# A change to a kernel

A Trainium2 kernel in raw Bass. Each change is traced through the code before it is run; then its result is given, and at the end why.

## The inputs

From the reference program:

~~~python
D_MODEL = 2048
BATCH = 1
SEQ = 256
DEPTH = 1
DEC_BATCH = 8
DEC_SEQ = 1
PAST_LEN = 2048
PAGE_SIZE = 128
D_MIX = D_MODEL
D_HGRN = D_MIX // 2
HGRN_DK = 128
HGRN_DV = 128
HGRN_HEADS = D_HGRN // HGRN_DV
D_FORGET = HGRN_HEADS * HGRN_DK
D_POOL = D_MIX - D_HGRN
POOL_WINDOWS = (2, 4, 8, 16)
N_POOL = len(POOL_WINDOWS)
D_PG = D_POOL // N_POOL
POOL_BUF = max(POOL_WINDOWS) - 1
D_IN = 2 * D_FORGET + 2 * D_HGRN + D_POOL
D_FF = -(-(8 * D_MODEL) // (3 * 256)) * 256
PLE_DIM = 256
CHUNK = 16
EPS = 1e-6
kernel_name = "hymba_hgrn2_multiscale_pool_decoder"
_drawn_inputs = setup_inputs
def setup_inputs(seed: int = 0) -> dict:
    key = jax.random.key(seed)
    ks = jax.random.split(key, 20)
    f32 = jnp.float32
    def nrm(k, shape, scale):
        return jax.random.normal(k, shape, f32) * scale
    def gain(k, shape):
        return 1.0 + 0.02 * jax.random.normal(k, shape, f32)
    return {
        'x_prompt': nrm(ks[0], (BATCH, SEQ, D_MODEL), 1.0),
        'x_sample': nrm(ks[1], (DEC_BATCH, DEC_SEQ, D_MODEL), 1.0),
        'state_hgrn': nrm(ks[2], (DEPTH, DEC_BATCH, HGRN_HEADS, HGRN_DK, HGRN_DV), 0.5),
        'state_pool': nrm(ks[3], (DEPTH, DEC_BATCH, POOL_BUF, D_POOL), 1.0),
        'p_prompt': nrm(ks[4], (DEPTH, BATCH, SEQ, PLE_DIM), 1.0),
        'p_sample': nrm(ks[5], (DEPTH, DEC_BATCH, DEC_SEQ, PLE_DIM), 1.0),
        'g_mix': gain(ks[6], (DEPTH, D_MODEL)),
        'w_in': nrm(ks[7], (DEPTH, D_MODEL, D_IN), D_MODEL ** -0.5),
        'lb_logits': nrm(ks[8], (DEPTH, D_FORGET), 0.5),
        'g_head': gain(ks[9], (DEPTH, HGRN_DV)),
        'w_pool': nrm(ks[10], (DEPTH, N_POOL, D_PG, D_PG), D_PG ** -0.5),
        'pool_scale': gain(ks[11], (DEPTH, D_POOL)),
        'w_out': nrm(ks[12], (DEPTH, D_MIX, D_MODEL), D_MIX ** -0.5),
        'g_ffn': gain(ks[13], (DEPTH, D_MODEL)),
        'w_gate_up': nrm(ks[14], (DEPTH, D_MODEL, 2 * D_FF), D_MODEL ** -0.5),
        'w_down': nrm(ks[15], (DEPTH, D_FF, D_MODEL), D_FF ** -0.5),
        'w_ple': nrm(ks[16], (DEPTH, PLE_DIM, D_MODEL), PLE_DIM ** -0.5),
        'g_ple': gain(ks[17], (DEPTH, D_MODEL)),
        'w_ple_gate': nrm(ks[18], (DEPTH, D_MODEL, D_MODEL), D_MODEL ** -0.5),
        'g_final': gain(ks[19], (D_MODEL,)),
    }
def setup_inputs(seed=0):
    import zlib
    import numpy as np
    out = dict(_drawn_inputs(seed))
    spreads = {}
    factors = {'g_head': 7.106, 'pool_scale': 5.444, 'g_ffn': 4.746, 'g_ple': 7.438, 'g_final': 2.91}
    for name, (base, spread) in spreads.items():
        noise = np.random.default_rng([zlib.crc32(name.encode()), seed]).standard_normal(out[name].shape)
        drawn = base * np.exp(spread * noise) if base else spread * noise
        out[name] = __import__('jax').numpy.asarray(drawn.astype(out[name].dtype))
    for name, factor in factors.items():
        out[name] = (out[name] * factor).astype(out[name].dtype)
    return out
~~~

## The kernel

This version passes the check below. Parts that the changes do not touch are left out, as marked.

~~~python
from contextlib import ExitStack
import numpy as np
import concourse.bass as bass
from concourse import mybir
ALU = mybir.AluOpType
ACT = mybir.ActivationFunctionType
F32 = mybir.dt.float32
F16 = mybir.dt.float16
U8 = mybir.dt.uint8
P = 128
D = 2048
KT = D // P
# ... lines 13 to 25 left out
LEVELS = 8
COLS = 512
BLOCK_KT = 2
TPG = COLS // P
# ... lines 30 to 43 left out
VEC_AT = {}
# ... lines 45 to 94 left out
for _ in range(OUT_GROUPS - 1):
    S_OUT_O.append(Stage(S_OUT_O[-1] if S_OUT_O else S_IN, 1, 4))
S_POOL = Stage(S_OUT_O[-1], 1, 2, closed=True)
S_OUT_O.append(Stage(S_POOL, 1, 4))
for _ in range(OUT_GROUPS):
    S_OUT_P.append(Stage(S_OUT_P[-1] if S_OUT_P else S_OUT_O[-1], 1, 4))
# ... lines 101 to 109 left out
IN_HALF = (0, 0, 0, 1, 1, 1, 0, 1, 0, 1)
IN_GATED = (0, 1, 3, 4, 6, 7)
# ... lines 112 to 180 left out
MASKS = P + 2 * (P - 2)
# ... lines 182 to 187 left out
def build(nc, io):
    with ExitStack() as ctx:
# ... lines 190 to 226 left out
        masks_f = big[:, 5 * D:5 * D + MASKS]
# ... lines 228 to 253 left out
        ident = sb("ident", [P, P])
        ones = sb("ones", [P, P])
        ident16 = sb("ident16", [P, P], F16)
        masks = sb("masks", [P, MASKS], U8)
# ... lines 258 to 295 left out
        id_in, c_in, v_in, p_in, buf_in = sem("id_in"), sem("c_in"), sem("v_in"), sem("p_in"), sem("buf_in")
# ... lines 297 to 301 left out
        x_blk_in, masks_ready, x_ready = sem("x_blk_in"), sem("masks_ready"), sem("x_ready")
# ... lines 303 to 329 left out
        w_in, w_out, w_ple, w_down, w_gate = (rows(io[n]) for n in ("w_in", "w_out", "w_ple", "w_down", "w_ple_gate"))
        w_gu = io["w_gate_up"].rearrange("o (k p) (s n) -> p (o k) s n", p=P, s=2)
        w_pool = io["w_pool"].rearrange("o g (k p) n -> p (o g) k n", p=P)
        block = ctx.enter_context(nc.Block())
        @block.sync
        def _(sp):
# ... lines 336 to 341 left out
                    dst = dst.rearrange("p (k s n) -> p k s n", k=BLOCK_KT, s=2)
                    for half in range(2):
                        sp.dma_start(dst[:, :, half, :], src[:, :, half, :]).then_inc(landed[s], 16)
                    return
                if len(src.shape) == 3:
                    dst = dst.rearrange("p (k n) -> p k n", k=src.shape[1])
                elif len(src.shape) == 4:
                    dst = dst.rearrange("p (g k n) -> p g k n", g=src.shape[1], k=src.shape[2])
                sp.dma_start(dst, src).then_inc(landed[s], 16)
            def std(w):
                return lambda i, j: w[:, 2 * j:2 * j + 2, bass.ds(i * COLS, COLS)]
            def one_tile(w):
                return lambda i, j: w[:, 8 * (j % 2):8 * (j % 2) + 8, (i * TPG + j // 2) * P:(i * TPG + j // 2 + 1) * P]
            def gate_up(i, j):
                return w_gu[:, 2 * j:2 * j + 2, :, bass.ds(i * 256, 256)]
            sp.dma_start(x_tok[:, 0, :], io["x_prompt"][0, 0:P, :]).then_inc(x_in[0], 16)
            sp.dma_start(x_tok[:, 1, :], io["x_prompt"][0, P:SEQ, :]).then_inc(x_in[1], 16)
            for i in range(S_IN.groups):
                for j in range(8):
                    load(S_IN, i, j, std(w_in)(IN_COLS[i], j), first=i == 0 and j < RAW_SLOTS)
            for i, st in enumerate(S_OUT_O):
                if i == OUT_GROUPS - 1:
                    for j in range(2):
                        load(S_POOL, 0, j, w_pool[:, 2 * j:2 * j + 2, :, :])
                for j in range(4):
                    load(st, 0, j, std(w_out)(i, j))
            for i, st in enumerate(S_OUT_P):
                for j in range(4):
                    load(st, 0, j, std(w_out)(i, 4 + j))
            for j in range(4):
                load(S_PLE, 0, j, w_ple[:, :, j * COLS:(j + 1) * COLS])
            with sp.Fori(0, S_FFN.groups) as i:
                for j in range(8):
                    load(S_FFN, i, j, gate_up(i, j))
            with sp.Fori(0, S_DOWN.groups) as i:
                for j in range(S_DOWN.bpg):
                    load(S_DOWN, i, j, std(w_down)(i, j))
            for j in range(8):
                load(S_GATE, 0, j, std(w_gate)(0, j))
            with sp.Fori(1, S_GATE.groups - 1) as i:
                for j in range(8):
                    load(S_GATE, i, j, std(w_gate)(i, j))
            for j in range(8):
                load(S_GATE, S_GATE.groups - 1, j, one_tile(w_gate)(S_GATE.groups - 1, j))
            for n, cols in enumerate((slice(0, Y_CUT), slice(Y_CUT, D))):
                sp.wait_ge(y_scaled_dve, n + 1)
                if n == 1:
                    sp.wait_ge(drained["dve"], drain_of("yp_3_0")[1])
                sp.dma_start(io["y_prompt"][0, 0:P, cols], y_tok[:, 0, cols]).then_inc(stored, 16)
            sp.wait_ge(y_scaled_dve, 3)
            sp.wait_ge(drained["act"], drain_of("yq_3")[1])
            sp.dma_start(io["y_sample"][:, 0, :].rearrange("b (c d) -> b c d", c=4), y_smp.rearrange("b (c d) -> b c d", c=4))\
                .then_inc(stored, 16)
            sp.wait_ge(stored, 16 * 5)
            sp.wait_ge(buf_stored, 16 * 3)
            sp.wait_ge(sf_out, 16 * QUADS)
            sp.wait_ge(state_out[0], 16 * PAIRS)
            sp.wait_ge(state_out[1], 16 * PAIRS)
        @block.gpsimd
        def _(pool):
            def load_state(h):
                pool.dma_start(state[:, h % 2, :, :], io["state_hgrn"][0, :, h, :, :].rearrange("b d v -> d b v"))\
                    .then_inc(state_in[h % 2], 16)
            for name, n in VEC_ROWS:
                at = VEC_AT[name][0]
                src = io[name].rearrange("a (k p) -> (a k) p", p=P) if name != "g_final" else \
# ... lines 408 to 414 stand in the diff
            pool.dma_start(ple_smp, io["p_sample"][0, :, 0, :]).then_inc(p_in, 16)
            pool.wait_ge(lo_done, 8)
            load_state(0)
            load_state(1)
            pool.wait_ge(drained["dve"], drain_of(f"n1_{KT - 1}")[1])
            pool.dma_start(buf_tok, io["state_pool"][0].rearrange("b j c -> (b j) c")).then_inc(buf_in, 16)
            pool.dma_start(io["new_pool_sample"][0, :, 0:POOL_BUF - 1, :], io["state_pool"][0, :, 1:POOL_BUF, :])\
                .then_inc(buf_stored, 16)
            nc.gpsimd.memset(scores[:, 0:2], 0.0)
            nc.gpsimd.memset(kv_wide[0], 0.0)
            for n in range(2):
                last = nc.gpsimd.memset(win[n][:, :, 0:WPAD], 0.0)
            last.then_inc(zero_ready, 1)
            pool.wait_ge(masks_ready, 1)
            def x_blocks(ns):
                for n in ns:
                    m, q = n // 4, n % 4
                    pool.wait_ge(lo_done, X_LOAD_AT + AHEAD + 2 * n // 3)
                    src = io["x_prompt"][0, 32 * m:32 * m + 32, :].rearrange("r (k q f) -> r k q f", q=4, f=32)
                    pool.dma_start(x_blk[32 * q:32 * q + 32, :, 32 * m:32 * m + 32], src[:, :, q, :]).then_inc(x_blk_in, 16)
            x_blocks(range(X_FIRST))
            for p in range(PAIRS):
                for h in (2 * p, 2 * p + 1):
                    pool.wait_ge(drained["dve"], drain_of(f"ou_{p}_3")[1])
                    pool.dma_start(io["new_hgrn_sample"][0, :, h, :, :].rearrange("b d v -> d b v"),
                                   state[:, h % 2, :, :]).then_inc(state_out[h % 2], 16)
                if p == 0:
                    x_blocks(range(X_FIRST, 4 * (SEQ // 32)))
                if p + 1 < PAIRS:
                    for h in (2 * p + 2, 2 * p + 3):
                        pool.wait_ge(s_lo_ready, h - 1)
                        pool.wait_ge(state_out[h % 2], 16 * (p + 1))
                        load_state(h)
                if p == 1:
                    pool.wait_ge(job_done, job_value("sb"))
                    nc.gpsimd.memset(kv_wide[1], 0.0).then_inc(zero_ready, 1)
            pool.wait_ge(drained["act"], drain_of("ut_1")[1])
            pool.dma_start(io["new_pool_prompt"][0, 0, :, :], u_last[0:POOL_BUF, :]).then_inc(buf_stored, 16)
            pool.dma_start(io["new_pool_sample"][0, :, POOL_BUF - 1, :], u_last[POOL_BUF:, :]).then_inc(buf_stored, 16)
            for k in range(1, KT, 2):
                pool.wait_ge(n_hi_ready, KT + k + 1)
                pool.wait_ge(xn_ready, X_SCALED + k + 1)
                nc.gpsimd.tensor_tensor(n_lo[:, k, :], ntmp(k), n_hi[:, k, :], ALU.subtract).then_inc(n_odd, 1)
        @block.scalar
        def _(act):
            def split(st, i, j):
                act.wait_ge(landed[st.raw_slot(j)], 16 * st.landed(i, j))
                b = st.block(i, j)
                if not (isinstance(b, int) and b < HL_SLOTS):
                    act.wait_ge(used, b - st.hl_before(i, j) + 1)
                nc.scalar.activation(hi[:, st.hl_slot(j), :], raw[:, st.raw_slot(j), :], ACT.Copy,
                                     scale=WSCALE).then_inc(hi_done, 1)
            def gates(st, i, ns, c, j=0, reuse=False):
                for n in ns:
                    if reuse:
                        act.wait_ge(acc_free, st.tile(i, n) - (TPG - 1))
                    wait_tile(act, st, i, n, j)
                    if st is S_IN and IN_KIND[i] == "f":
                        head, tail, smp = pieces(gate_t[:, n, :])
                        nc.scalar.activation(head, acc[:, n, 0:P], ACT.Sigmoid, scale=c)
                        nc.scalar.activation(backwards(tail), acc[:, n, P:SEQ], ACT.Sigmoid, scale=c)
                        nc.scalar.activation(smp, acc[:, n, SEQ:TOK], ACT.Sigmoid, scale=c).then_inc(gate_ready, 1)
                        continue
                    nc.scalar.activation(gate_t[:, n, :], acc[:, n, 0:TOK], ACT.Sigmoid, scale=c).then_inc(gate_ready, 1)
            def group(st, i, evac, nxt=None, between=None, done=AHEAD, late=0):
                for j in range(done, st.bpg):
# ... lines 481 to 494 left out
            act.dma_start(ident[:], io["c_ident"]).then_inc(id_in, 16)
            act.dma_start(x_smp, io["x_sample"][:, 0, :]).then_inc(x_in[2], 16)
# ... lines 497 to 543 left out
            def pack_keys(c, l):
                if l == 0:
                    act.wait_ge(acc_free, TPG * (3 * c + 2))
                    if c:
                        wait_job(f"lv_{c - 1}_{LEVELS - 2}")
# ... lines 549 to 557 left out
            def quad_part(c, r):
# ... lines 559 to 585 left out
                elif r == 22:
# ... lines 587 to 592 left out
                    act.dma_start(io["new_hgrn_prompt"][0, 0, 4 * c:4 * c + 4].rearrange("h d v -> d h v"), s_final[:])\
# ... lines 594 to 704 left out
            for n, cols in enumerate((slice(0, Y_CUT), slice(Y_CUT, Y_LATE))):
# ... lines 706 to 713 left out
                act.dma_start(io["y_prompt"][0, P:SEQ, cols], y_tok[:, 1, cols]).then_inc(stored, 16)
# ... lines 715 to 717 left out
        def _(dve):
            links = [0]
            stt, ts, tt = nc.vector.scalar_tensor_tensor, nc.vector.tensor_scalar, nc.vector.tensor_tensor
            def link(ins):
                if isinstance(ins, str):
                    dve.wait_ge(drained["dve"], drain_of(ins)[1])
                    return
                links[0] += 1
                ins.then_inc(chain, 1)
                dve.wait_ge(chain, links[0])
# ... lines 728 to 744 left out
            def newton(r, v, tmp):
                link(stt(tmp, r, -0.5, r, ALU.mult, ALU.mult))
                link(tt(tmp, tmp, v, ALU.mult))
                return stt(r, tmp, 1.5, r, ALU.add, ALU.mult)
            def token_rstd(name, n):
                ts(ss[:, 0:2], bank(name)[:, 0:2], 1.0 / D, EPS, ALU.mult, ALU.add)
                link(drain(ts(ss[0:NSAMP, 2:3], bank(name)[0:NSAMP, 2:3], 1.0 / D, EPS, ALU.mult, ALU.add), name))
# ... lines 752 to 754 left out
            def rstd_row(name, n):
                link(drain(ts(h_sq, bank(name)[:, 0:TOK], 1.0 / D, EPS, ALU.mult, ALU.add), name))
                nc.vector.reciprocal(rstd_bc, h_sq).then_inc(mean_ready, 1)
                dve.wait_ge(rstd_ready, n)
                return newton(rstd_bc, h_sq, tg32[:, 0, :])
            def drain(ins, name):
                ins.then_inc(drained["dve"], 1)
                return name
            def bank(name):
                return wrk[:, JOB[name] % JOB_BANKS, :]
            nc.vector.memset(idle16, 0.0).then_inc(idle_ready, 1)
            nc.vector.memset(ones[:], 1.0)
            nc.vector.memset(ss[:], 1.0)
            nc.vector.memset(ss10, 1.0).then_inc(const_ready, 1)
            dve.wait_ge(const_ready, 1)
            def half_squares(a):
                dve.wait_ge(x_in[a], 16)
                x = x_tok[:, a, HALF_D:]
                link(nc.vector.tensor_tensor_reduce(junk[:, HALF_D:], x, x, 1.0, 0.0, ALU.mult, ALU.add, sq_dve[:, a:a + 1]))
            half_squares(0)
            wait_job("xs")
            x_s = h_all[:, :, SEQ:TOK]
            link(drain(nc.vector.tensor_copy(x_s, bank("xs")[:, 0:KT * NSAMP].rearrange("p (k b) -> p k b", b=NSAMP)), "xs"))
            link(tt(xs_sq, x_s, x_s, ALU.mult))
            nc.vector.reduce_sum(xs_ssq, xs_sq.rearrange("p k b -> p b k"), axis=mybir.AxisListType.X).then_inc(xq_ready, 1)
            half_squares(1)
            wait_job("xq")
            drain(ts(ss10[:, 2:], bank("xq")[:, 0:NSAMP], 1.0 / D, EPS, ALU.mult, ALU.add), "xq")
            dve.wait_ge(sq_ready, 2)
            link(tt(ss10[:, 0:2], sq_act, sq_dve, ALU.add))
            link(ts(ss10[:, 0:2], ss10[:, 0:2], 1.0 / D, EPS, ALU.mult, ALU.add))
            dve.wait_ge(drained["dve"], drain_of("xq")[1])
            nc.vector.reciprocal(rs10, ss10).then_inc(mean_ready, 1)
            wait_job("vec")
            drain(nc.vector.tensor_copy(vec[:], bank("vec")[:, 0:NVEC]), "vec")
            dve.wait_ge(drained["dve"], drain_of("vec")[1])
            def v(name):
                at, n = VEC_AT[name]
                return vec[:, at:at + n]
            ts(gm8[:], v("g_mix"), NSCALE, None, ALU.mult).then_inc(const_ready, 1)
            dve.wait_ge(const_ready, 2)
            link(tt(xs_n, x_s, gm8[:].unsqueeze(2).to_broadcast([P, KT, NSAMP]), ALU.mult))
            dve.wait_ge(rstd_ready, 1)
            newton(rs10, ss10, nt10).then_inc(rs0_ready, 1)
            dve.wait_ge(rs0_ready, 1)
            def x_scaled(a, c):
                cols = slice(c * COLS, (c + 1) * COLS)
                ts(xn_tok[:, a, cols], x_tok[:, a, cols], rs10[:, a:a + 1], None, ALU.mult).then_inc(xn_ready, 1)
            def vectors():
                ts(gf8[:], v("g_ffn"), NSCALE, None, ALU.mult)
                ts(gh8[:], v("g_head"), NSCALE, None, ALU.mult)
                ts(ps8[:], v("pool_scale"), NSCALE * C_N, None, ALU.mult)
                tt(lbt[:, 0, :], v("lb_logits"), v("lb_logits"), ALU.subtract).then_inc(const_ready, 1)
            x_scaled(0, 0)
            tt(xs_n, xs_n, rs10[:, 2:].unsqueeze(1).to_broadcast([P, KT, NSAMP]), ALU.mult).then_inc(xs_ready, 1)
            split(S_IN, 0, 0)
            dve.wait_ge(ns_hi, 1)
            tt(n_lo[:, :, SEQ:TOK], xs_n, n_hi[:, :, SEQ:TOK], ALU.subtract).then_inc(ns_ready, 1)
            for k in range(KT):
                if k in EARLY_SPLITS:
                    split(S_IN, 0, EARLY_SPLITS.index(k) + 1)
                if k in (1, 3, 5):
                    x_scaled(0, k // 2 + 1)
                if k == VEC_K:
                    vectors()
                dve.wait_ge(n_hi_ready, k + 1)
                drain(stt(n_lo[:, k, 0:SEQ], bank(f"n1_{k}")[:, 0:SEQ], gm8[:, k:k + 1], n_hi[:, k, 0:SEQ],
# ... lines 822 to 830 stand in the diff
                link(ts(lbt[:, 3, :], lbt[:, 0, :], -1.0, 1.0, ALU.mult, ALU.add))
                link(ts(nomlb[:], lbt[:, 3, :], -1.0, None, ALU.mult))
            def ple_tokens():
                for k in range(2):
                    wait_job(f"pt_{k}")
                    link(ts(pt_hi[:, k, :], bank(f"pt_{k}")[:, 0:TOK], NSCALE, None, ALU.mult))
                    drain(stt(pt_lo[:, k, :], bank(f"pt_{k}")[:, 0:TOK], NSCALE, pt_hi[:, k, :],
                              ALU.mult, ALU.subtract), f"pt_{k}")
            def one(x, i, n=0):
                return x[:, bass.ds(i * TPG + n, 1)]
            def tile_of(x, i, n):
                return one(x, i, n).rearrange("p a t -> p (a t)")
            def evict_in(i):
                if i not in IN_GATED:
                    return
                gate0, at = IN_GATED.index(i) * TPG, TPG * IN_HALF[i]
                for n in range(TPG):
                    dve.wait_ge(gate_ready, gate0 + n + 1)
                    k = at + n
                    if IN_KIND[i] == "f":
                        ts(f_all[:, k, :], gate_t[:, n, :], lbt[:, 3, k:k + 1], lbt[:, 0, k:k + 1], ALU.mult, ALU.add)
                        ts(k_all[:, k, :], gate_t[:, n, :], nomlb[:, k:k + 1], lbt[:, 3, k:k + 1], ALU.mult, ALU.add)\
                            .then_inc(acc_free, 1)
                    elif IN_KIND[i] == "q":
                        head, tail, smp = pieces(q_all[:, k, :])
                        for dst, src, gate in zip((head, backwards(tail), smp), pieces(acc[:, n, :]), pieces(gate_t[:, n, :])):
                            last = stt(dst, src, C_N * QSCALE, gate, ALU.mult, ALU.mult)
                        last.then_inc(acc_free, 1)
                    else:
                        stt(sg_all[:, k, :], acc[:, n, 0:TOK], C_N, gate_t[:, n, :], ALU.mult, ALU.mult).then_inc(acc_free, 1)
            def halves(x, l):
                return x.rearrange("p h (n s k) -> p h n s k", s=2, k=1 << l)
            def level(c, l):
                hs, size = slice(4 * c, 4 * c + 4), 1 << l
                q, k, f = (halves(x[:, hs, 0:SEQ], l) for x in (q_all, k_all, f_all))
                wait_job(f"lv_{c}_{l}" if l < LEVELS - 1 else f"cr_{c}")
                dve.wait_ge(tot_ready, 7 * c + l)
                if l == LEVELS - 1:
                    shape = [P, 4, 1, size]
                    tt(k[:, :, :, 0], k[:, :, :, 0], f[:, :, :, 1, 0:1].to_broadcast(shape), ALU.mult).then_inc(lev_ready, 1)
                    return
                n = P // (2 * size)
                shape = [P, 4, n, size]
                for x, first in ((q, 1), (k, 0)):
                    for a in range(2):
                        at, own, other = slice(a * n, (a + 1) * n), first ^ a, 1 - (first ^ a)
                        last = tt(x[:, :, at, own], x[:, :, at, own], f[:, :, at, other, 0:1].to_broadcast(shape), ALU.mult)
                    last.then_inc(lev_ready, 1)
            def level_total(c, l):
                f = halves(f_all[:, 4 * c:4 * c + 4, 0:SEQ], l)
                dve.wait_ge(lev_ready, 16 * c + 2 * l + 3)
                tt(f[:, :, :, 0, 0], f[:, :, :, 0, 0], f[:, :, :, 1, 0], ALU.mult).then_inc(tot_ready, 1)
            def pair_states(p, bs):
                for h in range(2):
                    dve.wait_ge(state_in[h], 16 * (p + 1))
                for bb in bs:
                    name = f"ou_{p}_{bb}"
                    wait_job(name)
                    for n in range(4):
                        h, b = n // 2, 4 * (n % 2) + bb
                        s = state[:, h, b, :]
                        last = stt(s, s, f_all[:, 2 * p + h, SEQ + b:SEQ + b + 1], bank(name)[:, n * P:(n + 1) * P],
                                   ALU.mult, ALU.add)
                    drain(last, name)
            def sample_halves(c):
                hs, wide = slice(4 * c, 4 * c + 4), kv_wide[c]
# ... lines 897 to 899 left out
                link(ts(q16[:, hs, :, 0], q_s, Q_UP, None, ALU.mult))
# ... lines 901 to 904 left out
                link(nc.vector.tensor_copy(wide[1][:, :, :, 0:4:2], src[1]))
                tt(wide[0][:, :, :, 2:4], src[0], wide[0][:, :, :, 0:2], ALU.subtract)
                tt(wide[1][:, :, :, 1:4:2], src[1], wide[1][:, :, :, 0:4:2], ALU.subtract).then_inc(kv4_ready, 1)
            def take_diagonal(c):
# ... lines 909 to 912 left out
                for a in range(2):
                    wait_job(f"dg_{c}_{a}")
                    drain(nc.vector.copy_predicated(scores[:, a], masks[:, 0:P].unsqueeze(1).to_broadcast([P, 4, P]),
                                                    bank(f"dg_{c}_{a}").rearrange("p (h t) -> p h t", h=4)), f"dg_{c}_{a}")
            def take_scores(c, l):
# ... lines 918 to 920 left out
                if l == LEVELS - 2:
# ... lines 922 to 926 left out
                for a in range(2):
                    at = P + 2 * (P - (P >> l)) + a * n
                    mask = masks[:, at:at + n].unsqueeze(2)
# ... lines 930 to 948 left out
            def sample_rest(p, r):
# ... lines 950 to 955 left out
                elif r == 10:
# ... lines 957 to 959 left out
                    link(nc.vector.tensor_copy(o_smp[:, hs, :], parts[:, :, :, 1]))
                    drain(tt(o_smp[:, hs, :], o_smp[:, hs, :], parts[:, :, :, 0], ALU.add), f"os_{p}")
            def window(g):
# ... lines 963 to 968 left out
                link(tt(dst[:, :, WPAD + 1:], u[:, :, 1:SEQ], u[:, :, 0:SEQ - 1], ALU.add))
                m, n = 2, 1
                while m < w:
                    last, dst = dst, win[n % 2]
                    link(tt(dst[:, :, WPAD:], last[:, :, WPAD:], last[:, :, WPAD - m:WPAD - m + SEQ], ALU.add))
                    m, n = 2 * m, n + 1
                link(stt(dst[:, :, WPAD:WPAD + 16], dst[:, :, WPAD:WPAD + 16], float(w),
                         rcnt[:, g, :].unsqueeze(1).to_broadcast([P, 2, 16]), ALU.mult, ALU.mult))
                stt(u, dst[:, :, WPAD:], 1.0 / w, u, ALU.mult, ALU.subtract).then_inc(pool_ready, 1)
            def sample_windows():
                wait_job("ut_1")
                u_s = u_all[:, :, SEQ:TOK]
                link(tt(sb_sum[:], sb_sum[:], u_s, ALU.add))
# ... lines 982 to 1000 left out
            def sample_mix(c):
                hs = slice(4 * c, 4 * c + 4)
                link(stt(o_smp[:, hs], o_smp[:, hs], gh8[:, 0:1], sg_all[:, hs, SEQ:TOK], ALU.mult, ALU.mult))
                link(nc.vector.tensor_copy(m_hi[:, hs, SEQ:TOK], o_smp[:, hs]))
# ... lines 1005 to 1021 left out
            for b in range(MIX_END):
# ... lines 1023 to 1058 left out
                if b == RMS_AT:
                    dve.wait_ge(drained["act"], drain_of(f"o_{PAIRS - 1}")[1])
                    link(ts(ss_o[:], ss_o[:], 1.0 / P, EPS, ALU.mult, ALU.add))
                    nc.vector.reciprocal(rs_o[:], ss_o[:]).then_inc(mean_ready, 1)
                if b == ROOT_AT + 1:
                    dve.wait_ge(rstd_ready, 3)
                    link(newton(rs_o[:], ss_o[:], rt[:].rearrange("p (h a) -> p h a", a=2)))
# ... lines 1066 to 1068 left out
                if b == SAMPLE_ROOT_AT + 1:
                    dve.wait_ge(rstd_ready, 4)
                    link(newton(o_sq[:], o_ms[:], gate_t[:, 0, 0:HEADS * NSAMP].rearrange("p (h b) -> p h b", b=NSAMP)))
                    link(tt(o_smp[:], o_smp[:], o_sq[:], ALU.mult))
# ... lines 1073 to 1084 left out
                if b == OSS_AT:
                    wait_job("oss")
                    link(drain(ts(o_ms[:], bank("oss")[:, 0:64].rearrange("p (h b) -> p h b", b=NSAMP), 1.0 / P,
# ... lines 1088 to 1104 left out
            for a in range(2):
                ts(diag[:, a * P:(a + 1) * P], ident[:], rs[:, a:a + 1], None, ALU.mult)
            ts(diag_smp, ident[0:NSAMP, 0:NSAMP], rs[0:NSAMP, 2:3], None, ALU.mult).then_inc(diag_ready, 1)
# ... lines 1108 to 1191 left out
            at, n = VEC_AT["g_ple"]
            g_ple = vec[:, at:at + n]
# ... lines 1194 to 1226 left out
            link(drain(ts(ssp[0:NSAMP, 2:3], bank("ya")[0:NSAMP, 2:3], 1.0 / D, EPS, ALU.mult, ALU.add), "ya"))
# ... lines 1228 to 1230 left out
            link(drain(stt(ss[0:NSAMP, 2:3], bank("ys")[0:NSAMP, 2:3], 1.0 / D, ssp[0:NSAMP, 2:3], ALU.mult, ALU.add), "ys"))
# ... lines 1232 to 1241 left out
        def _(pe):
            mm = nc.tensor.matmul
            def stream(st, i, x_hi, x_lo, ready=None, layout=None, sigmoid_frees=False, woven=None):
                for j in range(st.bpg):
# ... lines 1246 to 1250 left out
                    for n in (j // 2,) if narrow else range(TPG):
# ... lines 1252 to 1258 left out
                        for kk in range(8 if narrow else BLOCK_KT):
                            at, kt = layout(j, n, kk) if layout else (kk * COLS + n * P, BLOCK_KT * j + kk)
                            if narrow:
                                at, kt = kk * P, 8 * (j % 2) + kk
                            wh = hi[:, st.hl_slot(j), at:at + P]
                            wl = lo[:, st.hl_slot(j), at:at + P]
# ... lines 1265 to 1297 left out
            for k in range(KT):
                last = nc.tensor.transpose(out[:, k * NSAMP:(k + 1) * NSAMP], x_smp[:, k * P:(k + 1) * P],
                                           ident[0:NSAMP, 0:NSAMP])
# ... lines 1301 to 1307 left out
            nc.tensor.transpose(job("vec")[:, 0:NVEC], vec_rows, ident[0:NVEC, 0:NVEC]).then_inc(job_done, 1)
# ... lines 1309 to 1313 left out
            def n_features(k):
# ... lines 1315 to 1318 left out
                nc.tensor.transpose(out[:, 0:P], xn_tok[:, 0, k * P:(k + 1) * P], ident[:])
                yield
                nc.tensor.transpose(out[:, P:SEQ], xn_tok[:, 1, k * P:(k + 1) * P], ident[:]).then_inc(job_done, 1)
# ... lines 1322 to 1334 left out
            def ple_features():
                pe.wait_ge(p_in, 32)
                outs = [job(f"pt_{k}") for k in range(2)]
                for k, out in enumerate(outs):
                    for a in range(2):
                        nc.tensor.transpose(out[:, a * P:(a + 1) * P], ple_tok[:, a, k * P:(k + 1) * P], ident[:])
                        yield
                for k, out in enumerate(outs):
                    nc.tensor.transpose(out[:, SEQ:TOK], ple_smp[:, k * P:(k + 1) * P], ident[0:NSAMP, 0:NSAMP])\
                        .then_inc(job_done, 1)
                yield
            def sample_kv(p):
                pe.wait_ge(kv4_ready, p // 2 + 1)
                out = job(f"kv_{p}").bitcast(F16)
                for n in range(8):
                    at = 16 * (p % 2) + 4 * (n % 4)
                    last = nc.tensor.transpose(out[:, n * P:(n + 1) * P],
                                               kv_wide[p // 2][:, n // 4, at:at + 4, :].rearrange("p c r -> p (c r)"),
# ... lines 1353 to 1356 left out
            def prompt_v(p):
                out = job(f"vt_{p}")
                for n in range(4):
                    last = nc.tensor.transpose(out[:, n * P:(n + 1) * P],
                                               v_all[:, 2 * p + n // 2, (n % 2) * P:(n % 2 + 1) * P], ident[:])
# ... lines 1362 to 1385 left out
            def level_scores(c, l):
# ... lines 1387 to 1390 left out
                for h in range(4):
                    q = q_all[:, 4 * c + h, 0:SEQ]
                    right = bass.AP(q.tensor, q.offset + size, [list(q.ap[0]), [P - size, 2], [2 * size, P >> (l + 1)], [1, size]])
                    last = mm(out[:, h * P:(h + 1) * P].rearrange("p (a n k) -> p a n k", a=2, k=size), k_pack[:, h, :], right,
# ... lines 1395 to 1407 left out
            def end_keys(p):
                out = job(f"ks_{p}")
                pe.wait_ge(lev_ready, 16 * (p // 2) + 16)
                for n in range(4):
                    last = nc.tensor.transpose(out[:, n * P:(n + 1) * P],
                                               k_all[:, 2 * p + n // 2, (n % 2) * P:(n % 2 + 1) * P], ident[:])
                    if n == 3:
                        last.then_inc(job_done, 1)
                    yield
            def pair_out(p):
                c = p // 2
                out = job(f"o_{p}")
                pe.wait_ge(drained["dve"], drain_of(f"lv_{c}_{LEVELS - 2}")[1])
                pe.wait_ge(drained["act"], drain_of(f"cr_{c}")[1])
                for h in range(2):
                    hq = 2 * (p % 2) + h
                    mm(out[:, 2 * h * P:(2 * h + 1) * P], scores[:, 0, hq, :], v_tok[:, hq, 0, :], start=True, stop=True)
                    yield
                    o1 = out[:, (2 * h + 1) * P:(2 * h + 2) * P]
                    mm(o1, scores[:, 2, hq, :], v_tok[:, hq, 0, :], start=True, stop=False)
                    yield
                    last = mm(o1, scores[:, 1, hq, :], v_tok[:, hq, 1, :], start=False, stop=True)
                    if h == 1:
                        last.then_inc(job_done, 1)
                    yield
            def end_states(c):
                out = job(f"sf_{c}")
                pe.wait_ge(drained["act"], drain_of(f"ks_{2 * c + 1}")[1])
                for h in range(4):
                    mm(out[:, h * P:(h + 1) * P], k_end_tok[:, h, 0, :], v_tok[:, h, 0, :], start=True, stop=False)
                    yield
                    last = mm(out[:, h * P:(h + 1) * P], k_end_tok[:, h, 1, :], v_tok[:, h, 1, :], start=False, stop=True)
                    if h == 3:
                        last.then_inc(job_done, 1)
                    yield
            def quad_jobs(c, r):
                if r == 0:
                    yield from diagonal(c)
                elif r in range(2, 16, 2):
                    yield from level_scores(c, r // 2 - 1)
                elif r in (9, 11):
                    yield from prompt_v(2 * c + (r - 9) // 2)
                elif r == 16:
                    yield from cross_scores(c)
                elif r in (18, 19):
                    yield from end_keys(2 * c + r - 18)
                elif r in (20, 21):
                    yield from pair_out(2 * c + r - 20)
                elif r == 22:
                    yield from end_states(c)
            def sample_jobs(p, r):
                if r == 0:
                    yield from sample_kv(p)
                elif r in (2, 4):
                    outer(p, (r - 2, r - 1))
                    yield
                elif r == 10:
                    out = job(f"os_{p}")
                    pe.wait_ge(q16_ready, p // 2 + 1)
                    pe.wait_ge(s_lo_ready, 2 * p + 2)
                    for n in range(2 * NSAMP):
                        h, b = n // NSAMP, n % NSAMP
                        mm(out[:, 2 * n:2 * n + 2], s_hi[h][:, b, :], q16[:, 2 * p + h, b, 0:2], start=True, stop=False)
                        last = mm(out[:, 2 * n:2 * n + 1], s_lo[h][:, b, :], q16[:, 2 * p + h, b, 0:1],
                                  start=False, stop=True)
                    last.then_inc(job_done, 1)
                    yield
            def buffer_sums():
                pe.wait_ge(buf_in, 16)
                pe.wait_ge(c_in, 16 * 3)
                out = job("sb")
                for k in range(8):
                    last = mm(out[:, k * NSAMP:(k + 1) * NSAMP], buf_tok[:, k * P:(k + 1) * P], win_sel[:, k // 2, :],
                              start=True, stop=True)
                    if k == 7:
                        last.then_inc(job_done, 1)
                    yield
            def last_u(n):
                pe.wait_ge(acc_free, (9 + n) * TPG)
                out = job(f"ut_{n}")
                for k in range(4):
                    last = nc.tensor.transpose(out[0:POOL_BUF + NSAMP, k * P:(k + 1) * P],
                                               u_all[:, 4 * n + k, SEQ - POOL_BUF:TOK], ident[:])
                    if k == 3:
                        last.then_inc(job_done, 1)
                    yield
            def sample_sums():
                out = job("oss")
                pe.wait_ge(osq_ready, 1)
                mm(out[:, 0:64], ones[:], o_sq[:].rearrange("p h b -> p (h b)"), start=True, stop=True).then_inc(job_done, 1)
                yield
            def o_features(j):
                out = job(f"ot_{j}")
                pe.wait_ge(xn_o, 4 * (j + 1))
                for n in range(4):
                    last = nc.tensor.transpose(out[:, n * P:(n + 1) * P], o_tok[:, 2 * j + n // 2, n % 2, :],
                                               backwards(ident[:]) if n % 2 else ident[:])
                    if n == 3:
                        last.then_inc(job_done, 1)
                    yield
            def in_jobs(b):
                if b == PT_AT:
                    yield from ple_features()
                for c in range(QUADS):
                    yield from quad_jobs(c, b - QUAD_AT[c])
                for p in range(PAIRS):
                    yield from sample_jobs(p, b - SAMPLE_AT[p])
                if b == BUF_AT:
                    yield from buffer_sums()
                if b in U_LAST_AT:
                    yield from last_u(U_LAST_AT.index(b))
                if b == OSS_AT:
                    yield from sample_sums()
                if b in O_MIX_AT:
                    yield from o_features(O_MIX_AT.index(b))
            for i in range(1, S_IN.groups):
                stream(S_IN, i, n_hi, n_lo, woven=lambda j: in_jobs(8 * i + j))
            def out_ready(j):
                if j == 0:
                    pe.wait_ge(drained["dve"], drain_of("ot_1")[1])
                    pe.wait_ge(mix_ready, 2)
                if j == 2:
                    pe.wait_ge(drained["dve"], drain_of(f"ot_{PAIRS - 1}")[1])
            for i, st in enumerate(S_OUT_O):
                if i == OUT_GROUPS - 1:
                    pe.wait_ge(pd_ready, 2)
                    stream(S_POOL, 0, pd_hi, pd_lo,
                           layout=lambda j, n, kk: ((n // 2 * 2 + kk) * 256 + n % 2 * P, 2 * (2 * j + n // 2) + kk))
                stream(st, 0, m_hi, m_lo, ready=out_ready if i == 0 else None,
                       woven=lambda j: in_jobs(IN_BLOCKS + 4 * i + j))
            pe.wait_ge(acc_free, S_POOL.t_end)
            for st in S_OUT_P:
                stream(st, 0, m_hi, m_lo, layout=lambda j, n, kk: (kk * COLS + n * P, 8 + BLOCK_KT * j + kk))
            def token_sums(name, summed, value):
                out = job(name)
                pe.wait_ge(summed, value)
                for n in range(3):
                    m = P if n < 2 else NSAMP
                    last = mm(out[0:m, n:n + 1], h_ssq[:, n * P:n * P + m], ones[:, 0:1], start=True, stop=True)
# ... lines 1547 to 1549 left out
                    token_sums("hs", out_chain, TPG + KT)
                if j == 2:
                    out = job("hb")
                    pe.wait_ge(diag_ready, 1)
                    mm(out[:, 0:SEQ], ones[:], diag, start=True, stop=True)
                    mm(out[:, SEQ:TOK], ones[0:NSAMP, :], diag_smp, start=True, stop=True).then_inc(job_done, 1)
            stream(S_PLE, 0, pt_hi, pt_lo, ready=sum_h, layout=lambda j, n, kk: (kk * COLS + n * P, kk))
            def ffn_ready(j):
                pe.wait_ge(n_ready, j + 1)
                pe.wait_ge(n_odd, j + 1)
            with pe.Fori(0, S_FFN.groups) as i:
                stream(S_FFN, i, n_hi, n_lo, ready=ffn_ready)
            out = job("es")
            pe.wait_ge(esum_ready, 2 * KT)
            mm(out[:, 0:TOK], ones[:], e_ssq, start=True, stop=True).then_inc(job_done, 1)
            with pe.Fori(0, S_DOWN.groups) as i:
                stream(S_DOWN, i, ff_hi, ff_lo, ready=lambda j: pe.wait_ge(ff_ready, j + 1))
            def y_transposes(c):
                ks = Y_GROUPS[c]
                pe.wait_ge(hg_ready, ks[-1] + 1)
                for a in range(2):
                    out = job(f"yp_{c}_{a}")
                    for n, k in enumerate(ks):
                        last = nc.tensor.transpose(out[:, n * P:(n + 1) * P], h_all[:, k, a * P:(a + 1) * P], ident[:])
                        if k == ks[-1]:
                            last.then_inc(job_done, 1)
                        yield
                out = job(f"yq_{c}")
                for n, k in enumerate(ks):
                    last = nc.tensor.transpose(out[0:NSAMP, n * P:(n + 1) * P], h_all[:, k, SEQ:TOK], ident[:])
                last.then_inc(job_done, 1)
                yield
            stream(S_GATE, 0, n_hi, n_lo, ready=lambda j: pe.wait_ge(n_ready, KT // 2 + 2 * j + 2))
            with pe.Fori(1, S_GATE.groups - 1) as i:
                stream(S_GATE, i, n_hi, n_lo, sigmoid_frees=True)
            stream(S_GATE, S_GATE.groups - 1, n_hi, n_lo, sigmoid_frees=True,
                   woven=lambda j: y_transposes(Y_AT.index(j)) if j in Y_AT else iter(()))
            def square_sums(name, src, done):
                out = job(name)
                pe.wait_ge(gate_chain, done)
                for n in range(3):
                    m = P if n < 2 else NSAMP
                    last = mm(out[0:m, n:n + 1], src[:, n * P:n * P + m], ones[:, 0:1], start=True, stop=True)
                last.then_inc(job_done, 1)
            def late_y(out, a, ks):
                rows, toks = (P, slice(a * P, (a + 1) * P)) if a < 2 else (NSAMP, slice(SEQ, TOK))
                for k in ks:
                    last = nc.tensor.transpose(out[0:rows, (k - 12) * P:(k - 11) * P], h_all[:, k, toks], ident[:])
                return last
            square_sums("ya", h_ssq, (KT - 1) * 3)
            pe.wait_ge(hg_ready, KT - 1)
            late = [job(f"yp_3_{a}") for a in range(2)]
            for a in range(2):
                late_y(late[a], a, range(12, 15))
            square_sums("ys", h_sq, (KT - 1) * 3 + 2)
            pe.wait_ge(hg_ready, KT)
            for a in range(2):
                late_y(late[a], a, (15,)).then_inc(job_done, 1)
            late_y(job("yq_3"), 2, range(12, 16)).then_inc(job_done, 1)
_INS = ["x_prompt", "x_sample", "state_hgrn", "state_pool", "p_prompt", "p_sample", "g_mix", "w_in", "lb_logits",
        "g_head", "w_pool", "pool_scale", "w_out", "g_ffn", "w_gate_up", "w_down", "w_ple", "g_ple", "w_ple_gate",
        "g_final"]
_OUTS = [("y_prompt", (1, SEQ, D)), ("y_sample", (NSAMP, 1, D)), ("new_hgrn_prompt", (1, 1, HEADS, DK, P)),
         ("new_pool_prompt", (1, 1, POOL_BUF, 1024)), ("new_hgrn_sample", (1, NSAMP, HEADS, DK, P)),
         ("new_pool_sample", (1, NSAMP, POOL_BUF, 1024))]
# ... lines 1615 to 1623 stand in the diff
    win = np.zeros((NSAMP, POOL_BUF, 4, NSAMP), np.float32)
    for g, w in enumerate(WINDOWS):
        rcnt[:, g] = 1.0 / np.minimum(np.arange(16) + 1, w)
        for b in range(NSAMP):
            win[b, POOL_BUF - (w - 1):, g, b] = 1.0
    return {"c_ident": np.eye(P, dtype=np.float32), "c_masks": masks, "c_rcnt": rcnt, "c_delta": delta,
            "c_win": win.reshape(NSAMP * POOL_BUF, 4, NSAMP)}
def kernel(**inputs):
    import concourse.bacc as _bacc
    from concourse.bass_utils import run_bass_kernel_spmd as _run
    nc = _bacc.Bacc("TRN2", target_bir_lowering=False, num_devices=1)
    arrays, io = {}, {}
    given = {n: np.ascontiguousarray(inputs[n]) for n in _INS} | _constants()
    for name, a in given.items():
        arrays[f"in_{name}_dram"] = a
        io[name] = nc.dram_tensor(f"in_{name}_dram", a.shape, mybir.dt.from_np(a.dtype), kind="ExternalInput").ap()
    for name, shape in _OUTS:
        io[name] = nc.dram_tensor(f"out_{name}_dram", shape, F32, kind="ExternalOutput").ap()
    build(nc, io)
    r = _run(nc, [arrays], core_ids=[0])
    return tuple(r.results[0][f"out_{name}_dram"] for name, _ in _OUTS)
~~~

## The check

Each version is built for the chip and then run in the instruction-level simulator with its race detector on. The run must end, and the outputs must be finite and agree with the reference within bounds. A version can fail by a data race, a semaphore race, a deadlock, NaN or inf, wrong values, a read of memory that it has not written, or a refusal by the build. The simulator fills memory that was never written with NaN and refuses most reads of bytes that still belong to an earlier tile.

## Change 1, to the kernel above

~~~diff
--- before.py
+++ after.py
@@ -408,7 +408,6 @@
                     io[name].rearrange("(k p) -> k p", p=P)
                 pool.dma_start(vec_rows[at:at + n, :], src).then_inc(v_in, 16)
             pool.wait_ge(x_in[1], 16)
-            pool.dma_start(masks_f, io["c_masks"]).then_inc(c_in, 16)
             pool.dma_start(rcnt[:], io["c_rcnt"]).then_inc(c_in, 16)
             pool.dma_start(win_sel[:], io["c_win"]).then_inc(c_in, 16)
             pool.dma_start(ple_tok, io["p_prompt"][0, 0].rearrange("(a p) d -> p a d", p=P)).then_inc(p_in, 16)
@@ -822,9 +821,17 @@
                           ALU.mult, ALU.subtract), f"n1_{k}")
             def constants():
                 dve.wait_ge(rstd_ready, 2)
-                dve.wait_ge(c_in, 48)
+                dve.wait_ge(c_in, 32)
                 nc.vector.tensor_copy(ident16[:], ident[:])
-                nc.vector.tensor_copy(masks[:], masks_f).then_inc(masks_ready, 1)
+                nc.vector.tensor_copy(masks[:, 0:P], ident[:])
+                for l in range(LEVELS - 2):
+                    for a in range(2):
+                        at, n = P + 2 * (P - (P >> l)) + a * (64 >> l), 64 >> l
+                        last = nc.vector.reduce_sum(masks_f[:, at:at + n],
+                                                    ident[:].rearrange("p (n s k) -> p n s k", s=2, k=1 << l)[:, :, a],
+                                                    axis=mybir.AxisListType.X)
+                link(last)
+                nc.vector.tensor_copy(masks[:, P:], masks_f[:, P:]).then_inc(masks_ready, 1)
                 link(nc.vector.reciprocal(lbt[:, 2, :], lbt[:, 1, :]))
                 link(tt(lbt[:, 2, :], lbt[:, 1, :], lbt[:, 2, :], ALU.mult))
                 link(tt(lbt[:, 0, :], lbt[:, 2, :], lbt[:, 2, :], ALU.subtract))
@@ -1615,9 +1622,9 @@
 def _constants():
     s, t = np.arange(P)[:, None], np.arange(P)[None, :]
     masks = [s == t]
-    for l in range(LEVELS - 2):
-        for a in range(2):
-            masks.append((s >> (l + 1) == t[:, 0:64 >> l]) & ((s >> l) % 2 == a))
+    for l in range(LEVELS - 1):
+        right = t[:, (t[0] >> l) % 2 == 1]
+        masks.append((s >> (l + 1) == right >> (l + 1)) & ((s >> l) % 2 == 0))
     masks = np.concatenate(masks, 1).astype(np.float32)
     delta = np.tile(np.eye(NSAMP, dtype=np.float32), (4, 1))
     rcnt = np.zeros((P, 4, 16), np.float32)
~~~

### Trace

1. The hunks, in the diff's order.
 - Hunk 1 (gpsimd): removes the DMA `masks_f <- io["c_masks"]`, with its 16 on `c_in`. The DMAs for `rcnt` and `win_sel` stay, 16 each on `c_in`.
 - Hunk 2 (vector, `constants`): lowers the wait on `c_in` from 48 to 32. It copies `ident` into `masks[:, 0:P]`, fills `masks_f[:, 128:380]` by twelve `reduce_sum` instructions, adds one `link(last)`, then copies `masks_f[:, P:]` into `masks[:, P:]` with the increment of `masks_ready`.
 - Hunk 3 (`_constants`): builds the host array `c_masks` with seven blocks of 64 columns after the diagonal.

2. Hunk 1, the count on `c_in`. The printed increments before the change are three DMAs on the gpsimd queue: 16 + 16 + 16 = 48. After the change they are `rcnt` and `win_sel`: 32. Is there a fourth source in left-out lines? If `c_delta` is loaded, it is somewhere not printed, and its semaphore is not visible. The earlier code gives evidence: vector waited for `c_in` 48 before reading `masks_f`. The Trainium skill's DMA page says that DMA completions are not ordered, and that increments of DMAs in flight together on one semaphore can fill each other's counts. With a fourth DMA on `c_in`, 48 would not have proved that the masks had landed, and such a wait would be a semaphore race. The passing code's 48 therefore fits exactly three DMAs. The new total is 32.

3. The waits that go with the removed increment. Two printed places wait on `c_in`. The first is `dve.wait_ge(c_in, 48)`, changed to 32, which the two remaining DMAs meet. The second is in the tensor engine's `buffer_sums`:
 `pe.wait_ge(buf_in, 16)`
 `pe.wait_ge(c_in, 16 * 3)`
 No hunk touches it. It asks for 48, and the semaphore stops at 32.

4. Is `buffer_sums` actually reached? `in_jobs(b)` has `if b == BUF_AT: yield from buffer_sums()`, and `in_jobs` is woven into the input and output streams. The value of `BUF_AT` is left out, but the job is needed: gpsimd has `pool.wait_ge(job_done, job_value("sb"))` at p == 1, and `sample_windows` adds to `sb_sum`. The job "sb" is issued only here, so the wait sits in the tensor engine's stream.

5. What follows when that wait is reached. The engine issues nothing more, so job "sb" never completes. Gpsimd stops at p == 1 before `kv_wide[1]` is zeroed, and never issues the stores for later pairs. Later matmul streams never run, hence `used` and `job_done` stop advancing, and sync's final waits on `stored` and `state_out` cannot be met. No clear or other increment of `c_in` appears in the printed code to rescue it. The run stalls on every schedule.

6. Hunk 2, the mask columns. For l = 0: n = 64, k = 1, a = 0 gives at = 128, a = 1 gives at = 192. For l = 3: P >> 3 = 16, at = 128 + 224 = 352, n = 8, and a = 1 gives 360. For l = 5: at = 128 + 248 = 376, n = 2, a = 1 gives 378, ending at 380. `MASKS` is 128 + 252 = 380, so the range is covered without gaps or overrun.

7. Mask values. The view `p (n s k)` at index a is [128, n, k], and the sum over k leaves [128, n]. Row p of the identity holds its one at column p, so entry (p, m) is 1 when p >> (l + 1) == m and (p >> l) % 2 == a. That is the formula of the old host masks. `take_scores` uses `at = P + 2 * (P - (P >> l)) + a * n`, the same layout. The values agree.

8. Legality of the new operands. `reduce_sum` along the free axis is a vector operation, with fp32 input and output in SBUF. Each input has a [P, n, k] view whose partition step is one row. The copy from fp32 to U8 converts 0 and 1 exactly, as the old copy did. Nothing here is a PSUM access.

9. Ordering around the new instructions. Does the copy read stale `masks_f`? The skill's vector page warns that a read after a write on the same engine needs a semaphore. Between the last reduce and the copy stands `link(last)`, which increments `chain` on the last reduce and waits for it. The eleven earlier reduces precede it on the engine's strict FIFO queue, and `last` is itself a later vector instruction than any of them. `ident` was already read by `ident16` at this point, and the reduces come after the same waits.

10. The bytes of `masks_f` in `big`. Before, the DMA wrote them after `x_in[1]`, and vector read them in this same spot, so nothing else could own them in that interval. The new writes fall inside it. Gpsimd's `pool.wait_ge(masks_ready, 1)` still follows the final reader of `masks_f`. No early reuse opens.

11. Hunk 3. For each l in 0 to 6, `right` is [1, 64], and each block is [128, 64]. The total is 128 + 448 = 576 columns, and the concatenation is consistent. No printed DMA reads `c_masks` any more, so its new shape reaches no SBUF tile.

12. Weighing. The mask arithmetic, its layout, the link and the reuse of `masks_f` all hold. One fault stands: `c_in` can reach only 32, while `buffer_sums` waits for 48. It does not depend on the schedule, and no wrong data comes before it, since the engine stops rather than reading. The remaining doubt is an unseen increment of `c_in` in left-out lines, which the old wait of 48 argues against. The forecast is a deadlock, with the tensor engine held at `pe.wait_ge(c_in, 16 * 3)`.

Verdict before the run: it deadlocks (chance of passing: 3 in 100).

### Result

The version deadlocked.

~~~text
DeadlockException: Deadlock detected!
simulate(): machine quiescent with 6 timeline(s) still parked — deadlock:
  The program has branches, so an instruction said to be still to come may never run.
  Core 0: PE is stuck at I-5820 (EventSemaphore, just before kernel.py:1487): c_in (Sem117) is 32 and must be >= 48. Everything found on this core that adds to it has run; PL I-709 (DMACopy, kernel.py:412) is the last in program order.
  Core 0: PL is stuck at I-805 (EventSemaphore, just before kernel.py:403): s_lo_ready (Sem145) is 3 and must be >= 4. DVE I-2710 (TensorTensor, kernel.py:962) would add 1, but comes 8 instructions after I-2698, where DVE is stuck; 4 more instructions would add to it.
  Core 0: SP is stuck at I-157 (DMACopy, kernel.py:350): lo_done (Sem105) is 49 and must be >= 50. DVE I-2706 (TensorScalarPtr, kernel.py:729) would add 1, but comes 6 instructions after I-2698, where DVE is stuck; 168 more instructions would add to it.
  Core 0: DVE is stuck at I-2698 (TensorCopy, kernel.py:1061): job_done (Sem110) is 52 and must be >= 53. PE I-5835 (Matmult, kernel.py:1487) would add 1, but comes 15 instructions after I-5820, where PE is stuck; 51 more instructions would add to it.
  Core 0: ACT is stuck at I-1191 (EventSemaphore, just before kernel.py:555): lev_ready (Sem146) is 19 and must be >= 21. DVE I-2702 (TensorTensor, kernel.py:884) would add 1, but comes 3 instructions after I-2698, where DVE is stuck; 12 more instructions would add to it.
~~~

## Trying a fix

Step 3 found this fault: PE at I-5820 wants `c_in` at 48, holds 32, and everything found that adds has run. The line left behind by the removed DMA is `pe.wait_ge(c_in, 16 * 3)` in `buffer_sums`; it must count the two remaining DMAs, as vector's wait already does.

~~~diff
--- before.py
+++ after.py
@@ -1482,5 +1482,5 @@
             def buffer_sums():
                 pe.wait_ge(buf_in, 16)
-                pe.wait_ge(c_in, 16 * 3)
+                pe.wait_ge(c_in, 16 * 2)
                 out = job("sb")
                 for k in range(8):
~~~

The wait now equals the full total of `rcnt` and `win_sel`, so it passes only when both have landed and `win_sel` is safe to read. Job "sb" then completes and the other parked engines can move on. Vector had already passed `constants` in the failing run, so its reduces executed. What remains is a fault in the later part, such as wrong mask values, which steps 6 and 7 argue against. A pass is likely. Chance of passing: 94 in 100.

The patched version passed the check.

The run confirms that the threshold was the only fault the check could see; a chip was not tried. The patch cures it: PE still waits for both remaining DMAs in full, with no added order and nothing of the change given up. The reduces, the `masks` copies and the rewritten `_constants` passed only together, so no hunk is proven alone. No other printed wait on `c_in` needs mending.

## Why change 1 failed

The rule comes from the code: a semaphore that is never cleared can reach only the sum of its increments, so every threshold on it has to stay within that sum. Before the change, the mask DMA supplied 16 of the 48. The DMA page of the Trainium skill says that only the full increment shows all data landed, so under the patched wait of 32 the `win_sel` read stays ordered. A chip would hang as well (not run).

The trace in hindsight. The forecast was right. Steps 3 and 5 decided it, and both hold.

Step 2 inferred from the old wait that no left-out DMA adds to `c_in`; the message settles this. Its reason went too far: a fourth DMA on `c_in` would not have made the old wait a race if its increment was ordered after that wait, or after the three increments that the wait counted. Step 4 inferred that `BUF_AT` is reached; the stop inside `buffer_sums` settles it. In step 5, gpsimd does stop at p == 1, but at `pool.wait_ge(s_lo_ready, h - 1)` with h = 5, ahead of the `job_value("sb")` wait that step 4 named.

Step 10's claim that nothing else owned the bytes of `masks_f` rested partly on left-out lines. The pass of the patched version, with the mask code unchanged, supports steps 6 to 11 in the simulator only.

Recounted: 16 + 16 = 32; level 3 at columns 352 and 360; level 5 at 376 and 378, ending at 380; host array 128 + 7 * 64 = 576.

To carry over. When a change removes an increment of a shared semaphore, list every wait on that semaphore on every engine and compare each threshold with the sum of the increments that remain. Adjusting the wait beside the edited code is not enough.
